# A change to a kernel

A Trainium2 kernel in raw Bass. Each change is traced through the code before it is run; then its result is given, and at the end why.

## The inputs

From the reference program:

~~~python
D_MODEL = 1024
BATCH = 1
SEQ = 512
DEPTH = 1
GRID_W = 64
NA_WIDTH = D_MODEL // 2
NA_HEADS = 8
NA_HEAD_DIM = NA_WIDTH // NA_HEADS
WIN_ROWS_MAX = 8
WIN_COLS = 16
POOL_WIDTH = D_MODEL - NA_WIDTH
POOL_WINDOWS = (2, 4, 8, 16)
POOL_GROUPS = len(POOL_WINDOWS)
POOL_GROUP_DIM = POOL_WIDTH // POOL_GROUPS
MIX_WIDTH = NA_WIDTH + POOL_WIDTH
IN_WIDTH = 3 * NA_WIDTH + POOL_WIDTH
D_FF = -(-8 * D_MODEL // (3 * 256)) * 256
EPS = 1e-6
HEAD_DIM = 64
N_HEADS = 8
N_KV_HEADS = 2
GROUP = N_HEADS // N_KV_HEADS
WINDOW = 128
BLOCK = 128
ATTN_SCALE = HEAD_DIM ** -0.5
ATTN_WIDTH = N_HEADS * HEAD_DIM
KV_WIDTH = N_KV_HEADS * HEAD_DIM
CONV_GROUPS = 8
CONV_WIDTH = CONV_GROUPS * 64
CONV_K = 3
IN_WIDTH_2 = ATTN_WIDTH + 2 * KV_WIDTH + 3 * CONV_WIDTH + 2 * D_MODEL
D_FF_2 = 2816
FFN_CONV_K = 3
NORM_EPS = 1e-5
_drawn_inputs = setup_inputs
def setup_inputs(seed=0):
    out = dict(first_inputs(seed))
    for name, value in second_inputs(seed + 1).items():
        if name != "x":
            out[name + "_2"] = value
    return out
def setup_inputs(seed=0):
    import zlib
    import numpy as np
    out = dict(_drawn_inputs(seed))
    spreads = {}
    factors = {'norm1_g': 3.579,
     'q_norm_g': 8.0,
     'k_norm_g': 8.0,
     'rpb': 5.164,
     'pool_scale': 4.05,
     'norm2_g': 3.542,
     'mix_norm_2': 3.828,
     'b_in_2': 3.375,
     'sinks_2': 64.0,
     'ffn_norm_2': 23.24,
     'final_norm_2': 7.721}
    for name, (base, spread) in spreads.items():
        noise = np.random.default_rng([zlib.crc32(name.encode()), seed]).standard_normal(out[name].shape)
        drawn = base * np.exp(spread * noise) if base else spread * noise
        out[name] = __import__('jax').numpy.asarray(drawn.astype(out[name].dtype))
    for name, factor in factors.items():
        out[name] = (out[name] * factor).astype(out[name].dtype)
    return out
~~~

## The kernel

This version passes the check below. Parts that the changes do not touch are left out, as marked.

~~~python
from contextlib import ExitStack
import concourse.bass as bass
from concourse import mybir
ALU = mybir.AluOpType
ACT = mybir.ActivationFunctionType
F32 = mybir.dt.float32
F32R = mybir.dt.float32r
AX_X = mybir.AxisListType.X
P = 128
MASKED = -1e30
def two_blocks(
    nc, x, norm1_g, w_in, q_norm_g, k_norm_g, rpb, w_pool, pool_scale, w_out, norm2_g, w_gate, w_up,
    w_down, mix_norm_2, w_in_2, b_in_2, sinks_2, conv_w_2, w_attn_branch_2, w_conv_branch_2,
    w_out_2, ffn_norm_2, w_up_2, ffn_conv_w_2, w_down_2, final_norm_2, out,
):
    T, D = x.shape[1], x.shape[2]
    KC = D // P
    NT = T // P
    F = w_gate.shape[2]
    FC = F // P
    assert (T, D, F, w_up_2.shape[2]) == (512, 1024, 2816, 2 * F)
    HALF = KC * P
    GROUPS = [(g, min(KC, FC - g)) for g in range(0, FC, KC)]
    HEADS, HD = 8, 64
    GRID = 64
    ROWS = T // GRID
    RB, CB = rpb.shape[2], rpb.shape[3]
    UNITS = 16
    IN1 = 0
    OUT1 = IN1 + 2 * D // 256
    FFN1 = OUT1 + D // 256
    FFN_PANELS = FC + len(GROUPS) * D // 256
    IN2 = FFN1 + FFN_PANELS
    MIX2 = IN2 + 9
    OUT2 = MIX2 + 2 * KC
    FFN2 = OUT2 + D // 256
    PANELS = FFN2 + FFN_PANELS
    with ExitStack() as ctx:
        def sb(name, shape, dt=F32):
            return ctx.enter_context(nc.sbuf_tensor(name, shape, dt))
        def sem(name):
            return ctx.enter_context(nc.semaphore(name))
        ps = ctx.enter_context(nc.psum_tensor("ps", [P, 8, 512], F32))
# ... lines 44 to 73 left out
        mid = sb("mid", [P, 14400])
        vec_of = {}
        vec_loads = []
        V_ROWS = [0, 0, 0]
        def vector_rows(name, tile, src):
            vec_of[name] = sum(V_ROWS[:tile]) + V_ROWS[tile]
            vec_loads.append((tile, V_ROWS[tile], src))
            V_ROWS[tile] += src.shape[0]
# ... lines 82 to 88 left out
        Q_ROW = V_ROWS[0]
        V_ROWS[0] += 2
        taps = ffn_conv_w_2[0].rearrange("t (r c) -> t r c", c=P)
        FR = 2 * FC
# ... lines 93 to 95 left out
        NV = sum(V_ROWS)
        vec = sb("vec", [P, NV])
        def col(name, i=0):
            return vec[:, bass.ds(vec_of[name] + i, 1)]
# ... lines 100 to 106 left out
        PAD = 8
        U = T + 2 * PAD
# ... lines 109 to 112 left out
        BR = 256
# ... lines 114 to 123 left out
        CZ = T + 4
# ... lines 125 to 144 left out
        mm_done = sem("mm_done")
        evacuated = sem("evacuated")
# ... lines 147 to 167 left out
        qk_inverted = sem("qk_inverted")
        qk_ready = sem("qk_ready")
        v_turned = sem("v_turned")
        v_ready = sem("v_ready")
# ... lines 172 to 181 left out
        heads_hi = sem("heads_hi")
        heads_ready = sem("heads_ready")
        pads_cleared = sem("pads_cleared")
        win_step = sem("win_step")
# ... lines 186 to 193 left out
        tap_vec = sem("tap_vec")
        conv_gated = sem("conv_gated")
        conv_hi = sem("conv_hi")
        conv_ready = sem("conv_ready")
        gate_done = sem("gate_done")
        mix_step = sem("mix_step")
# ... lines 200 to 213 left out
        def chunk(t, k):
            return t[:, bass.ds(k * T, T)]
        def low_of(t):
            return t.bitcast(F32)
        def bank(n, m):
            return ps[:, (2 * (n % 2) if n >= 0 else 6) + m, :]
        def static(n):
            return isinstance(n, int)
        def ffn_plan(base):
            plan, n = [], base
            for f0, nf in GROUPS:
                plan.append((n, n + nf, f0, nf))
                n += nf + D // 256
            return plan
        LAG = 3
        SPAN = UNITS + LAG
        def beside(first, count, units):
            steps = [(n, m, k) for n in range(first, first + count) for m in range(2)
                     for k in range(0, KC, 2)]
            cut = [len(steps) * u // units for u in range(units + 1)]
            return [steps[a:b] for a, b in zip(cut, cut[1:])] + [[] for _ in range(SPAN - units)]
        BESIDE1 = beside(IN1 + 6, 2, 12)
        BESIDE2 = beside(IN2 + 4, 5, 15)
        IN2_ORDER = (0, 1, 2, 3, 5, 7, 6, 8, 4)
        CONV_PART = {IN2 + 3: (0, 0), IN2 + 4: (1, 0), IN2 + 5: (2, 0),
                     IN2 + 6: (1, 1), IN2 + 7: (2, 1), IN2 + 8: (0, 1)}
        def ends(part):
            return [u for u, steps in enumerate(BESIDE2) for n, m, k in steps
                    if CONV_PART[n][0] == part and k == KC - 2]
        CX_END, CB_END = ends(2), [0, 0] + ends(0)
        CONV_AT = [(x + 1, x + 2, max(x + 3, y + 1), max(x + 3, y + 1) + 1) for x, y in zip(CX_END, CB_END)]
        POOL_AT = {4: 0, 7: 1, 10: 2, 13: 3}
        def probs(p, u):
            return p[:, u % 4, :] if u % 4 < 2 else sq[:, u % 4 - 2, :]
        def unit1(u):
            return u // 2, ((3, 0) if u % 2 == 0 else (1, 2))
        def keys1(b):
            return (b - 1, b) if b else (0, 3)
        def unit2(u):
            return u // 2, ((0, 1) if u % 2 == 0 else (2, 3))
        def inner(ap):
            return ap.rearrange("p (w x) -> p w x", x=GRID)[:, :, 8:56].rearrange("p w (b c) -> p b w c", c=16)
        def border(ap):
            return ap.rearrange("p (w e c) -> p w e c", e=8, c=8)[:, :, 0:8:7, :]
        def rows_up(ap, dim):
            dims = [list(d) for d in ap.ap]
            offset = ap.offset + (ROWS - 1) * dims[dim][0]
            dims[dim][0] = -dims[dim][0]
            return bass.AP(ap.tensor, offset, dims)
        def inner_q(ap):
            return rows_up(ap[:, P:T].rearrange("p (b c w) -> p b w c", b=3, c=16), 2)
        def border_q(ap):
            return rows_up(ap[:, 0:P].rearrange("p (e c w) -> p w e c", e=2, c=8), 1)
        def by_chunk(ap):
            return ap.rearrange("p (w j c) -> p j w c", j=4, c=16)
        def twice(ap):
            return bass.AP(ap.tensor, ap.offset, [list(ap.ap[0]), [0, 2], list(ap.ap[-1])])
        block = ctx.enter_context(nc.Block())
        @block.sync
        def _(sp):
            for t in range(NT):
                sp.dma_start(x_in[:, t, :], x[0, t * P:(t + 1) * P, :]).then_inc(x_landed[t], 16)
            def load(n, s, srcs, chunks=KC):
                for m, src in enumerate(srcs):
                    if not static(n) or n >= 2:
                        sp.wait_ge(w_lo_ready, 2 * n + m - 3)
                    sp.dma_start(
                        w_stage[:, s, m * HALF:(m + 1) * HALF].rearrange("p (k c) -> p k c", c=P)[:, 0:chunks, :],
                        src.rearrange("(k p) c -> p k c", p=P)).then_inc(w_landed[s][m], 16)
            def cols(w, c):
                return w[:, bass.ds(c, P)]
            def load_pairs(n0, panels, w, c0):
                with sp.Fori(0, panels // 2) as i:
                    for j in range(2):
                        c = c0 + i * 512 + j * 256
                        load(n0 + 2 * i + j, (n0 + j) % 2, [cols(w, c), cols(w, c + P)],
                             w.shape[0] // P)
            def load_ffn(base, w_g, w_u, up0, w_d):
                for n0, nd, f0, nf in ffn_plan(base):
                    with sp.Fori(0, nf // 2) as i:
                        for j in range(2):
                            c = i * 256 + (f0 + j) * P
                            load(n0 + 2 * i + j, (n0 + j) % 2, [cols(w_g, c), cols(w_u, c + up0)])
                    load_pairs(nd, D // 256, w_d[f0 * P:(f0 + nf) * P, :], 0)
            for n in range(2):
                load(IN1 + n, n % 2, [cols(w_in[0], n * 256), cols(w_in[0], n * 256 + P)])
            for tile, r, src in vec_loads[1:]:
                sp.dma_start(vec_rows[r:r + src.shape[0], tile, :], src).then_inc(vec_landed, 16)
# ... lines 302 to 307 left out
            for n in range(2, 4):
                load(IN1 + n, n % 2, [cols(w_in[0], n * 256), cols(w_in[0], n * 256 + P)])
            sp.wait_ge(bias_cleared, 1)
            run = (ROWS - 1) * CB + 16
# ... lines 312 to 316 left out
            sp.dma_start(w_pool_sb[:, :, :], w_pool[0].rearrange("g c d -> c g d")).then_inc(pool_w_landed, 16)
            load_pairs(IN1 + 4, 4, w_in[0], 1024)
            load_pairs(OUT1, D // 256, w_out[0], 0)
            load_ffn(FFN1, w_gate[0], w_up[0], 0, w_down[0])
            for i, p in enumerate(IN2_ORDER):
                load(IN2 + i, (IN2 + i) % 2, [cols(w_in_2[0], 256 * p), cols(w_in_2[0], 256 * p + P)])
            with sp.Fori(0, KC) as i:
                c = i * P
                load(MIX2 + 2 * i, MIX2 % 2,
                     [cols(w_attn_branch_2[0], c), cols(w_conv_branch_2[0], c)], 4)
                load(MIX2 + 2 * i + 1, (MIX2 + 1) % 2,
                     [cols(w_in_2[0], c + 2304), cols(w_in_2[0], c + 2304 + D)])
            load_pairs(OUT2, D // 256, w_out_2[0], 0)
# ... lines 330 to 336 left out
        def _(pool):
            def select(ap, in_, base, pattern, mult, cmp=ALU.is_ge, fill=MASKED):
                return pool.affine_select(out=ap, in_=in_, compare_op=cmp, fill=fill, base=base,
                                          pattern=pattern, channel_multiplier=mult)
            def low_part(n, s):
                for m in range(2):
                    pool.wait_ge(w_hi_ready, 2 * n + m + 1)
                    c = slice(m * HALF, (m + 1) * HALF)
                    pool.tensor_tensor(w_lo[:, s, c], w_stage[:, s, c], low_of(w_hi[:, s, c]),
                                       ALU.subtract).then_inc(w_lo_ready, 1)
# ... lines 347 to 390 left out
            select(mask2[:, 0, P:2 * P], mask2[:, 0, P:2 * P], 0, [[-1, P]], 1).then_inc(mask_ready, 1)
            with pool.Fori(3, PANELS // 2) as i:
                for j in range(2):
                    low_part(2 * i + j, j)
            low_part(PANELS - 1, (PANELS - 1) % 2)
        @block.scalar
        def _(act):
            tile, r, src = vec_loads[0]
            act.dma_start(vec_rows[r:r + src.shape[0], tile, :], src).then_inc(norm1_landed, 16)
            def wait_apart(signal, value):
                act.wait_ge(signal, value)
                act.sem_inc(waits_passed, 1)
            def high_part(n, s, m):
                act.wait_ge(w_landed[s][m], 8 * n - 8 * s + 16)
                if not static(n) or n >= 2:
                    act.wait_ge(mm_done, 2 * n + m - 3)
                c = slice(m * HALF, (m + 1) * HALF)
                act.activation(w_hi[:, s, c], w_stage[:, s, c], ACT.Copy).then_inc(w_hi_ready, 1)
            def ahead(n, s, blocks=(0, 1)):
                if not static(n) or n + 2 < PANELS:
                    for m in blocks:
                        high_part(n + 2, s, m)
            def norm_chunk(r, m, par, gain):
                act.activation(chunk(h_hi, m), chunk(xT, m), ACT.Copy, scale=col(gain, m)).then_inc(x_scaled, 1)
                if r or m >= 2:
                    wait_apart(sq_added, KC * r + m - 1)
                act.activation(sq[:, par, :], chunk(xT, m), ACT.Square).then_inc(x_squared, 1)
            def norm_root(r):
                act.wait_ge(norm_summed, r + 1)
                e = 0 if r < 2 else 1
                act.activation(rms[:, :], ps[:, 4, :], ACT.Sqrt, scale=1.0 / D,
                               bias=eps[:, e:e + 1]).then_inc(norm_rooted, 1)
            act.wait_ge(const_step, 3)
            act.wait_ge(norm1_ready, 1)
            for m in range(KC):
                act.wait_ge(x_ready, m + 1)
                act.activation(chunk(h_hi, m), chunk(xT, m), ACT.Copy, scale=col("norm1", m)).then_inc(x_scaled, 1)
                if m in (1, 2):
                    high_part(0, 0, m - 1)
            high_part(1, 1, 0)
            high_part(1, 1, 1)
            for m in range(KC):
                act.activation(chunk(sq_start, m), chunk(xT, m), ACT.Square).then_inc(x_squared, 1)
            def qk_squares(n):
                for c in (2 * n, 2 * n + 1):
                    act.wait_ge(evacuated, c + 1)
                    if c >= 2:
                        act.wait_ge(qk_summed, c - 1)
                    act.activation(p1[:, c % 2, :], (q1 if c < 4 else k1)[:, c % 4, :],
                                   ACT.Square).then_inc(qk_squared, 1)
            def qk_roots(n):
                for c in (2 * n, 2 * n + 1):
                    act.wait_ge(qk_summed, c + 1)
                    if c >= 2:
                        act.wait_ge(qk_ready, c - 1)
                    act.activation(pt1[:, c % 2, :], ps[:, 5 + c % 2, :], ACT.Sqrt,
                                   scale=1.0 if c < 4 else 1.0 / HD,
                                   bias=eps[:, 2:3] if c < 4 else eps[:, 0:1]).then_inc(qk_rooted, 1)
# ... lines 449 to 458 left out
            def exps(u, p):
                act.wait_ge(scores_read, u + 1)
                for i in range(2):
                    q = probs(p, u)[:, i * 256:(i + 1) * 256]
                    act.activation(q, q, ACT.Exp, scale=-1.0, bias=neg_max[:, u % 2, i:i + 1],
                                   accum_out=exp_sum[:, u % 2, i:i + 1]).then_inc(exp_done, 1)
            def copy_pt(u, pt):
                act.wait_ge(probs_turned, u + 1)
                if u >= 2:
                    act.wait_ge(pv_done, u - 1)
                act.activation(pt[:, u % 2, :], ps[:, 6, :], ACT.Copy).then_inc(pt_ready, 1)
            for u in range(SPAN):
                if u < UNITS:
                    exps(u, p1)
                if 2 <= u < UNITS + 2:
                    copy_pt(u - 2, pt1)
                if u >= 6 and u % 4 == 2:
# ... lines 476 to 478 left out
                    act.activation(border(chunk(g_hi, a)), border_q(ps[:, 7, :]), ACT.Copy).then_inc(heads_hi, 1)
                for n, m, k in BESIDE1[u]:
                    if k == KC - 2:
                        ahead(n, n % 2, [m])
                if u in POOL_AT:
                    g = POOL_AT[u]
                    act.wait_ge(pool_mm, g + 1)
                    act.activation(chunk(g_hi, 4 + g), ps[:, g, :], ACT.Copy, scale=col("pool", g))\
                       .then_inc(pool_hi, 1)
            def update_norm(n0, r, gain):
                with act.Fori(0, 2) as i:
                    for j in range(2):
                        n = n0 + 2 * i + j
                        for e in range(2):
                            m = 4 * i + 2 * j + e
                            if gain != "final":
                                ahead(n, (n0 + j) % 2, [e])
                            wait_apart(evacuated, 2 * n + e + 1)
                            if gain == "final":
                                act.activation(chunk(yT, m), chunk(xT, m), ACT.Copy, scale=col(gain, m))\
# ... lines 499 to 503 left out
            def ffn(base, r, second):
                done = FC if second else 0
                for gi, (n0, nd, f0, nf) in enumerate(ffn_plan(base)):
                    if gi == 0:
                        norm_root(r)
                    with act.Fori(0, nf // 2) as i:
                        for j in range(2):
                            n = n0 + 2 * i + j
                            f = done + f0 + j + 2 * i
                            gate, up = (f_cv if second else f_in)[:, j, 0:T], (f_cv if second else f_in)[:, 2 + j, 0:T]
                            ahead(n, (n0 + j) % 2)
                            wait_apart(evacuated, 2 * n + 1)
                            if second:
                                c = f0 + j + 2 * i
                                act.activation(gate, f_in[:, j, 2:2 + T], ACT.Copy,
                                               scale=col("fconv2", c)).then_inc(f_tap_act, 1)
                                wait_apart(evacuated, 2 * n + 2)
                                act.activation(up, f_in[:, 2 + j, 2:2 + T], ACT.Copy,
                                               scale=col("fconv2", c + FC)).then_inc(f_tap_act, 1)
# ... lines 523 to 525 left out
                            act.activation(chunk(g_hi, 2 * i + j), up, ACT.Copy).then_inc(f_hi, 1)
                    if gi < len(GROUPS) - 1:
                        with act.Fori(0, 2) as i:
                            for j in range(2):
                                ahead(nd + 2 * i + j, (nd + j) % 2)
                    elif not second:
                        update_norm(nd, 2, "mix")
                    else:
                        ahead(nd, nd % 2)
                        ahead(nd + 1, (nd + 1) % 2)
                        update_norm(nd, 4, "final")
            update_norm(OUT1, 1, "norm2")
            ffn(FFN1, 1, False)
            def add_bias(ap, n, m, b):
                act.wait_ge(evacuated, 2 * n + m + 1)
                act.activation(ap, ap, ACT.Identity, bias=col("b_in", b)).then_inc(in2_biased, 1)
            norm_root(2)
            for n in range(3):
                ahead(IN2 + n, (IN2 + n) % 2)
                for m in range(2):
                    j = 2 * n + m
                    add_bias(q2[:, j, :] if j < 4 else (k2[:, 0, :] if j == 4 else v2_t), IN2 + n, m, j)
            ahead(IN2 + 3, (IN2 + 3) % 2)
            for u in range(SPAN):
                g = UNITS + u
                if u < UNITS:
                    exps(g, p2)
                    act.activation(exp_sink[:, g % 2, :], neg_max[:, g % 2, :], ACT.Exp,
                                   bias=sink[:, u // 2:u // 2 + 1]).then_inc(sink_done, 1)
                if 2 <= u < UNITS + 2:
                    copy_pt(g - 2, pt2)
                if u >= 6 and u % 4 == 2:
                    a = (u - 6) // 4
                    act.wait_ge(pv_done, UNITS + 4 * a + 4)
                    act.activation(chunk(g_hi, a), ps[:, 7, :], ACT.Copy).then_inc(heads_hi, 1)
                for c, at in enumerate(CONV_AT):
                    if u == at[0]:
                        act.wait_ge(cz_ready, c + 1)
                        act.activation(cy[:, c % 2, :], cz[:, c % 2, 2:2 + T], ACT.Copy,
                                       scale=col("conv", 8 + c)).then_inc(tap_act, 1)
                    elif u == at[2]:
                        act.wait_ge(conv_gated, c + 1)
                        act.activation(chunk(g_hi, 4 + c), cy[:, c % 2, :], ACT.Copy).then_inc(conv_hi, 1)
                for n, m, k in BESIDE2[u]:
                    if k == KC - 2:
                        ahead(n, n % 2, [m])
# ... lines 572 to 574 left out
            def gate_pair(m):
                for e in range(2):
                    wait_apart(evacuated, 2 * MIX2 + 4 * m + 3 + e)
                    act.activation(gates[:, e, :], gates[:, e, :], ACT.Sigmoid,
                                   bias=col("b_in", 18 + KC * e + m)).then_inc(gate_done, 1)
            def merged_high(m):
                act.wait_ge(mix_step, 3 * m + 3)
                act.activation(chunk(g_hi, m), chunk(merged, m), ACT.Copy).then_inc(merged_hi, 1)
            with act.Fori(0, KC - 1) as i:
                ahead(MIX2 + 2 * i, MIX2 % 2)
                gate_pair(i)
                ahead(MIX2 + 1 + 2 * i, (MIX2 + 1) % 2)
            ahead(OUT2 - 2, OUT2 % 2)
            for m in range(KC - 1):
# ... lines 589 to 603 left out
        def _(dve):
            def take_in(n, m, par, out):
                dve.wait_ge(mm_done, 2 * n + m + 1)
                dve.tensor_tensor(out, bank(par, m), rs[:, :], ALU.mult).then_inc(evacuated, 1)
            def add_squares(r, m, squares):
                dve.wait_ge(x_squared, KC * r + m + 1)
                if not static(m) or m:
                    dve.wait_ge(sq_added, KC * r + m)
                dve.wait_ge(sum_cleared, r + 1)
                dve.tensor_tensor(sq_sum[:, :], sq_sum[:, :], squares, ALU.add).then_inc(sq_added, 1)
            def x_low(r, m, gain):
                dve.wait_ge(x_scaled, KC * r + m + 1)
                dve.scalar_tensor_tensor(chunk(h_lo, m), chunk(xT, m), col(gain, m),
                                         low_of(chunk(h_hi, m)), ALU.mult, ALU.subtract)\
                   .then_inc(h_ready, 1)
            def norm_low(r, m, par, gain):
                x_low(r, m, gain)
                add_squares(r, m, sq[:, par, :])
            def norm_factor(r):
                dve.wait_ge(norm_rooted, r + 1)
                dve.reciprocal(rs[:, :], rms[:, :]).then_inc(rs_ready, 1)
                dve.memset(sq_sum[:, :], 0.0).then_inc(sum_cleared, 1)
                dve.wait_ge(rs_ready, r + 1)
# ... lines 627 to 642 left out
            def qk_take(n):
                for m in range(2):
                    c = 2 * n + m
                    if c >= 4:
                        take_in(n, m, n, k1[:, c - 4, :])
                        continue
                    dve.wait_ge(mm_done, c + 1)
                    b = bank(n or -1, m)
                    dve.tensor_tensor(inner_q(q1[:, c, :]), inner(b), inner(rs[:, :]), ALU.mult)
                    dve.tensor_tensor(border_q(q1[:, c, :]), border(b), border(rs[:, :]),
                                      ALU.mult).then_inc(evacuated, 1)
            def qk_norm(n):
                for c in (2 * n, 2 * n + 1):
                    dve.wait_ge(qk_rooted, c + 1)
                    dve.reciprocal(pt1[:, c % 2, :], pt1[:, c % 2, :]).then_inc(qk_inverted, 1)
                    dve.wait_ge(qk_inverted, c + 1)
                    x_ = (q1 if c < 4 else k1)[:, c % 4, :]
                    dve.scalar_tensor_tensor(x_, x_, col("q" if c < 4 else "k"), pt1[:, c % 2, :],
                                             ALU.mult, ALU.mult).then_inc(qk_ready, 1)
            def v_take(n):
                for m in range(2):
                    a = 2 * (n - 4) + m
                    if a >= 2:
                        dve.wait_ge(v_turned, a - 1)
                    dve.wait_ge(mm_done, 2 * n + m + 1)
                    dve.tensor_tensor(v_t[:, m, 0:T].rearrange("p (j w c) -> p j w c", j=4, c=16),
                                      by_chunk(bank(n, m)), by_chunk(rs[:, :]), ALU.mult).then_inc(evacuated, 1)
            def v_copy(a):
                dve.wait_ge(v_turned, a + 1)
                dve.tensor_copy(v1[:, :, a * P:(a + 1) * P],
                                ps[:, 6 + a % 2, :].rearrange("p (j c) -> p j c", j=4)).then_inc(v_ready, 1)
# ... lines 674 to 688 left out
            def negated_scores(u, p, tables, factor, bound):
                for i, table in enumerate(tables):
                    c = slice(i * 256, (i + 1) * 256)
                    ins = dve.tensor_tensor_reduce(
                        out=probs(p, u)[:, c], in0=ps[:, 4 + u % 2, c], in1=table, scale=-factor,
                        scalar=bound, op0=ALU.add, op1=ALU.min, accum_out=neg_max[:, u % 2, i:i + 1])
                ins.then_inc(scores_read, 1)
# ... lines 696 to 704 left out
            v_take(5)
            def pool_sums(n, m):
                g = 2 * (n - 6) + m
                if g >= 2:
                    dve.wait_ge(pool_mm, g - 1)
                body = u_pad[:, m, PAD:PAD + T]
                take_in(n, m, n, body)
                dve.wait_ge(evacuated, 2 * n + m + 1)
                src, n_in = u_pad[:, m, :], U
                for k in range(g + 1):
                    d = 1 << k
                    o = win[:, k % 2, 0:n_in - d]
                    dve.tensor_tensor(o, src[:, 0:n_in - d], src[:, d:n_in], ALU.add).then_inc(win_step, 1)
                    dve.wait_ge(win_step, steps_before(g) + k + 1)
                    src, n_in = win[:, k % 2, :], n_in - d
            def pool_means(g):
                m = g % 2
                body = u_pad[:, m, PAD:PAD + T]
                w = 1 << g
                sums = win[:, m, PAD - w:PAD - w + T]
                def ends(ap):
                    return ap.rearrange("p (b x) -> p b x", x=8)[:, 0:64:63, :]
                dve.tensor_tensor(edge[:, m, :, :], ends(sums), inv_edge[:, g, :, :], ALU.mult).then_inc(win_step, 1)
                dve.wait_ge(win_step, steps_before(g) + g + 2)
                dve.tensor_tensor(edge[:, m, :, :], edge[:, m, :, :], ends(body), ALU.subtract).then_inc(win_step, 1)
                dve.wait_ge(win_step, steps_before(g) + g + 3)
                dve.scalar_tensor_tensor(body, sums, 0.5 / w, body, ALU.mult, ALU.subtract).then_inc(win_step, 1)
                dve.wait_ge(win_step, steps_before(g) + g + 4)
                dve.tensor_copy(ends(body), edge[:, m, :, :]).then_inc(pool_in, 1)
            def steps_before(g):
                return sum(4 + i for i in range(g))
            for u in range(SPAN):
# ... lines 737 to 741 left out
                    at = [bias[:, (2 * h + s) * 256:(2 * h + s + 1) * 256] for s in range(2)]
                    negated_scores(u, p1, [at[b == 0] for b in bs], 1.0, -4 * MASKED)
                if u == 0:
                    v_copy(2)
                    v_copy(3)
                    dve.memset(u_pad[:, :, 0:PAD], 0.0)
                    dve.memset(u_pad[:, :, PAD + T:U], 0.0).then_inc(pads_cleared, 1)
                    dve.wait_ge(pads_cleared, 1)
                    dve.wait_ge(edge_ready, 1)
                if 1 <= u <= UNITS:
                    normalise(u - 1, p1)
                if u >= 6 and u % 4 == 2:
                    a = (u - 6) // 4
                    dve.wait_ge(heads_hi, a + 1)
                    dve.tensor_tensor(inner(chunk(g_lo, a)), inner_q(ps[:, 7, :]),
                                      inner(low_of(chunk(g_hi, a))), ALU.subtract)
                    dve.tensor_tensor(border(chunk(g_lo, a)), border_q(ps[:, 7, :]),
                                      border(low_of(chunk(g_hi, a))), ALU.subtract).then_inc(heads_ready, 1)
                if u + 1 in POOL_AT:
                    pool_means(POOL_AT[u + 1])
                for n, m, k in BESIDE1[u]:
                    if k == KC - 2:
                        pool_sums(n, m)
                if u in POOL_AT:
                    g = POOL_AT[u]
                    dve.wait_ge(pool_hi, g + 1)
                    dve.scalar_tensor_tensor(chunk(g_lo, 4 + g), ps[:, g, :], col("pool", g),
                                             low_of(chunk(g_hi, 4 + g)), ALU.mult, ALU.subtract)\
                       .then_inc(pool_ready, 1)
            def update(n, e, par, m):
                dve.wait_ge(mm_done, 2 * n + e + 1)
                dve.tensor_tensor(chunk(xT, m), chunk(xT, m), bank(par, e), ALU.add).then_inc(evacuated, 1)
            def update_norm(n0, r, gain):
                with dve.Fori(0, 2) as i:
                    for j in range(2):
                        n = n0 + 2 * i + j
                        for e in range(2):
                            update(n, e, n0 + j, 4 * i + 2 * j + e)
                        for e in range(2):
                            dve.wait_ge(evacuated, 2 * n + e + 1)
                            if gain == "final":
                                add_squares(r, 4 * i + 2 * j + e, sq[:, e, :])
                            else:
                                norm_low(r, 4 * i + 2 * j + e, e, gain)
            def ffn(base, r, second):
                done = FC if second else 0
                norm_factor(r)
                for gi, (n0, nd, f0, nf) in enumerate(ffn_plan(base)):
                    with dve.Fori(0, nf // 2) as i:
                        for j in range(2):
                            n = n0 + 2 * i + j
# ... lines 793 to 796 left out
                            if second:
                                c = f0 + j + 2 * i
                                for tap in range(2):
                                    for e in range(2):
# ... lines 801 to 803 left out
                                        else:
                                            dve.wait_ge(evacuated, 2 * n + e + 1)
                                            dve.wait_ge(f_tap_act, 2 * (f - FC) + e + 1)
                                        dve.scalar_tensor_tensor(
# ... lines 808 to 811 left out
                            else:
                                dve.wait_ge(evacuated, 2 * n + 2)
                            t = f_cv if second else f_in
                            gate, up = t[:, j, 0:T], t[:, 2 + j, 0:T]
# ... lines 816 to 818 left out
                            dve.tensor_tensor(chunk(g_lo, 2 * i + j), up, low_of(chunk(g_hi, 2 * i + j)),
                                              ALU.subtract).then_inc(f_ready, 1)
                    if gi < len(GROUPS) - 1:
                        with dve.Fori(0, 2) as i:
                            for j in range(2):
                                for e in range(2):
# ... lines 825 to 831 left out
            for n in range(3):
                for m in range(2):
                    j = 2 * n + m
                    take_in(IN2 + n, m, IN2 + n, q2[:, j, :] if j < 4 else (k2[:, 0, :] if j == 4 else v2_t))
            dve.wait_ge(in2_biased, 5)
            dve.tensor_copy(k2[0:HD, 1, :], k2[HD:P, 0, :])
            dve.tensor_copy(k2[HD:P, 1, :], k2[0:HD, 0, :]).then_inc(k2_ready, 1)
            for m in range(2):
                take_in(IN2 + 3, m, IN2 + 3, cb[:, m, :])
            dve.wait_ge(v_turned, 5)
            dve.tensor_copy(v2[:, :, :], ps[:, 6, :].rearrange("p (n c) -> p n c", n=4)).then_inc(v_ready, 1)
            dve.wait_ge(pads_cleared, 2)
            dve.wait_ge(mask_ready, 1)
            def conv_stage(c, stage):
                m, y = c % 2, cy[:, c % 2, :]
                if stage == 0:
                    dve.wait_ge(in2_biased, 6 + c + 1)
                    dve.scalar_tensor_tensor(cz[:, m, 2:2 + T], cc[:, c, :], col("b_in", 10 + c), cx[:, m, :],
                                             ALU.add, ALU.mult).then_inc(cz_ready, 1)
                elif stage == 1:
                    dve.wait_ge(cz_ready, c + 1)
                    dve.wait_ge(tap_act, c + 1)
                    for tap in range(2):
                        if tap:
                            dve.wait_ge(tap_vec, 2 * c + 1)
                        dve.scalar_tensor_tensor(y, cz[:, m, 1 - tap:1 - tap + T], col("conv", 4 * (1 - tap) + c), y,
                                                 ALU.mult, ALU.add).then_inc(tap_vec, 1)
                elif stage == 2:
                    dve.wait_ge(tap_vec, 2 * c + 2)
                    dve.scalar_tensor_tensor(y, cb[:, c, :], col("b_in", 6 + c), y, ALU.add, ALU.mult)\
                       .then_inc(conv_gated, 1)
                else:
                    dve.wait_ge(conv_hi, c + 1)
                    dve.wait_ge(conv_gated, c + 1)
                    dve.tensor_tensor(chunk(g_lo, 4 + c), y, low_of(chunk(g_hi, 4 + c)), ALU.subtract)\
                       .then_inc(conv_ready, 1)
            for u in range(SPAN):
                g = UNITS + u
                if u < UNITS:
                    h, bs = unit2(u)
                    dve.wait_ge(scores_done, g + 1)
                    dve.wait_ge(probs_turned, g - 3)
                    negated_scores(g, p2, [mask2[:, int(b > 0), :] for b in bs], HD ** -0.5,
                                   neg_sink[:, h:h + 1])
                if 1 <= u <= UNITS:
                    normalise(g - 1, p2)
                if u >= 6 and u % 4 == 2:
                    a = (u - 6) // 4
                    dve.wait_ge(heads_hi, 4 + a + 1)
                    dve.tensor_tensor(chunk(g_lo, a), ps[:, 7, :], low_of(chunk(g_hi, a)), ALU.subtract)\
                       .then_inc(heads_ready, 1)
                for c, at in enumerate(CONV_AT):
                    if u in at:
                        conv_stage(c, at.index(u))
                for n, m, k in BESIDE2[u]:
                    if k == KC - 2:
                        part, half = CONV_PART[n]
                        take_in(n, m, n, (cb[:, 2 * half + m, :], cc[:, 2 * half + m, :], cx[:, m, :])[part])
            def take_branches(m):
                n = MIX2 + 2 * m
                for e in range(2):
                    dve.wait_ge(mm_done, 2 * n + e + 1)
                    dve.tensor_copy(branch[:, e, :], bank(MIX2, e)).then_inc(evacuated, 1)
            def merge(m):
                n = MIX2 + 2 * m + 1
                for e in range(2):
                    take_in(n, e, MIX2 + 1, gates[:, e, :])
                for e in range(2):
                    dve.wait_ge(gate_done, 2 * m + e + 1)
                    dve.tensor_tensor(branch[:, e, :], branch[:, e, :], gates[:, e, :], ALU.mult).then_inc(mix_step, 1)
                dve.wait_ge(mix_step, 3 * m + 2)
                dve.tensor_tensor(chunk(merged, m), branch[:, 0, :], branch[:, 1, :], ALU.add).then_inc(mix_step, 1)
                dve.wait_ge(mix_step, 3 * m + 3)
            def merged_low(m):
                dve.wait_ge(merged_hi, m + 1)
                dve.tensor_tensor(chunk(g_lo, m), chunk(merged, m), low_of(chunk(g_hi, m)), ALU.subtract)\
                   .then_inc(merged_ready, 1)
            with dve.Fori(0, KC - 1) as i:
                take_branches(i)
                merge(i)
# ... lines 912 to 928 left out
        def _(pe):
            def step(par, blocks, k, operands, first, last, banks=None):
                for m in blocks:
                    x_hi, x_lo = operands(m, k)
                    w = slice(m * HALF + k * P, m * HALF + (k + 1) * P)
                    wh, wl = w_hi[:, par, w], w_lo[:, par, w]
                    for i, (a, b) in enumerate(((wh, x_hi), (wh, x_lo), (wl, x_hi))):
                        ins = pe.matmul(bank(par if banks is None else banks, m), a, b, start=first and i == 0, stop=last and i == 2)
                    if last:
                        ins.then_inc(mm_done, 1)
            def open_block(n, m):
                pe.wait_ge(w_lo_ready, 2 * n + m + 1)
                if not static(n) or n >= 2:
                    pe.wait_ge(evacuated, 2 * n + m - 3)
            def of(hi, lo):
                return lambda m, k: (hi[:, k * T:(k + 1) * T], lo[:, k * T:(k + 1) * T])
            H, G = of(h_hi, h_lo), of(g_hi, g_lo)
            def panel(n, par, operands, ready=None, base=0, order=range(KC)):
                order = list(order)
                for blocks in ([(0, 1)] if ready is not None else [(0,), (1,)]):
                    for m in blocks:
                        open_block(n, m)
                    for a, k in enumerate(order):
                        if ready is not None:
                            pe.wait_ge(ready, base + k + 1)
                        step(par % 2, blocks, k, operands, a == 0, a == len(order) - 1)
            def norm_sum(r):
                pe.wait_ge(sq_added, KC * (r + 1))
                pe.matmul(ps[:, 4, :], ones[:, :], sq_sum[:, :], start=True, stop=True).then_inc(norm_summed, 1)
# ... lines 958 to 968 left out
            def qk_sum(n):
                for c in (2 * n, 2 * n + 1):
                    pe.wait_ge(qk_squared, c + 1)
                    if c >= 2:
                        pe.wait_ge(qk_rooted, c - 1)
                    pe.matmul(ps[:, 5 + c % 2, :], head_ones[:, :], p1[:, c % 2, :], start=True, stop=True)\
                      .then_inc(qk_summed, 1)
            def turn_v(a):
                pe.wait_ge(evacuated, 2 * (4 + a // 2) + a % 2 + 1)
                if a == 0:
                    pe.wait_ge(qk_rooted, 8)
                if a >= 2:
                    pe.wait_ge(v_ready, a - 1)
                for j in range(4):
                    ins = pe.transpose(ps[:, 6 + a % 2, j * P:(j + 1) * P], v_t[:, a % 2, j * P:(j + 1) * P], ident[:, :])
                ins.then_inc(v_turned, 1)
            def block(n, m):
                open_block(n, m)
                for k in range(KC):
                    step(n % 2, [m], k, H, k == 0, k == KC - 1)
# ... lines 989 to 994 left out
            block(1, 0)
            pe.wait_ge(vec_landed, 16 * (len(vec_loads) + 4))
            at = 0
            for tile, rows in enumerate(V_ROWS):
# ... lines 999 to 1003 left out
            pe.wait_ge(const_step, 4)
            panel(2, 2, H)
            qk_sum(0)
            for n in (3, 4):
# ... lines 1008 to 1019 left out
            def turn_probs(u, p):
                pe.wait_ge(probs_ready, u + 1)
                if u:
                    pe.wait_ge(pt_ready, u)
                for j in range(4):
                    ins = pe.transpose(ps[:, 6, j * P:(j + 1) * P], probs(p, u)[:, j * P:(j + 1) * P], ident[:, :])
                ins.then_inc(probs_turned, 1)
            def values(u, h, bs, pt, value, keys):
                pe.wait_ge(pt_ready, u + 1)
                if u % 4 == 0 and u:
                    pe.wait_ge(heads_ready, u // 4)
                rows = slice(HD * (h % 2), HD * (h % 2) + HD)
                for i, b in enumerate(bs):
                    seen = [(s, j) for s, j in enumerate(keys(b)) if j >= 0]
                    for s, j in seen:
                        ins = pe.matmul(ps[rows, 7, b * P:(b + 1) * P], value(h, j),
                                        pt[:, u % 2, (2 * i + s) * P:(2 * i + s + 1) * P],
                                        start=(s, j) == seen[0], stop=(s, j) == seen[-1])
                ins.then_inc(pv_done, 1)
            def beside_unit(steps):
                for n, m, k in steps:
                    if k == 0:
                        open_block(n, m)
                    for kk in (k, k + 1):
                        step(n % 2, [m], kk, H, kk == 0, kk == KC - 1)
            pe.wait_ge(qk_ready, 8)
            for u in range(SPAN):
                if u < UNITS:
                    h, bs = unit1(u)
                    if u >= 2:
                        pe.wait_ge(scores_read, u - 1)
                    r = slice(HD * (h % 2), HD * (h % 2) + HD)
                    for i, b in enumerate(bs):
                        keys = by_chunk(k1[r, h // 2, :])
                        keys = keys[:, b - 1:b + 1] if b else keys[:, 0:4:3]
                        ins = pe.matmul(ps[:, 4 + u % 2, i * 256:(i + 1) * 256],
                                        q1[r, h // 2, b * P:(b + 1) * P], keys, start=True, stop=True)
                    ins.then_inc(scores_done, 1)
                beside_unit(BESIDE1[u])
                if u == 0:
                    turn_v(2)
                    turn_v(3)
                    pe.wait_ge(pool_w_landed, 16)
                if u in POOL_AT:
                    g = POOL_AT[u]
                    pe.wait_ge(pool_in, g + 1)
                    pe.matmul(ps[:, g, :], w_pool_sb[:, g, :], u_pad[:, g % 2, PAD:PAD + T], start=True,
                              stop=True).then_inc(pool_mm, 1)
                if 2 <= u < UNITS + 2:
                    if u == 2:
                        pe.wait_ge(v_ready, 4)
                    turn_probs(u - 2, p1)
                if u >= LAG:
                    values(u - LAG, *unit1(u - LAG), pt1, lambda h, j: v1[:, j, h * HD:(h + 1) * HD], keys1)
            def panels(n0, pairs, operands, order=None, first=0):
                order = list(order or range(KC))
                with pe.Fori(first, pairs) as i:
                    for j in range(2):
                        panel(n0 + 2 * i + j, n0 + j, operands, order=order)
            pe.wait_ge(pool_ready, 4)
            for m in range(2):
                open_block(OUT1, m)
            for a, k in enumerate([4, 5, 6, 7, 0, 1, 2, 3]):
                if k == 0:
                    pe.wait_ge(heads_ready, 3)
                if k == 3:
                    pe.wait_ge(heads_ready, 4)
                step(0, (0, 1), k, G, a == 0, a == KC - 1)
            panel(OUT1 + 1, 1, G)
            panels(OUT1, 2, G, first=1)
            def ffn(base, r, done):
                for gi, (n0, nd, f0, nf) in enumerate(ffn_plan(base)):
                    if gi == 0:
                        panel(n0, n0, H, h_ready, KC * r)
                        norm_sum(r)
                        panel(n0 + 1, n0 + 1, H)
                    panels(n0, nf // 2, H, first=0 if gi else 1)
                    panel(nd, nd, G, f_ready, done + f0, range(nf))
                    panel(nd + 1, nd + 1, G, order=range(nf))
                    panels(nd, 2, G, range(nf), first=1)
            ffn(FFN1, 1, 0)
            panel(IN2, IN2, H, h_ready, 2 * KC)
            norm_sum(2)
            panel(IN2 + 1, IN2 + 1, H)
            panel(IN2 + 2, IN2 + 2, H)
            for m in range(2):
                open_block(IN2 + 3, m)
                for k in range(KC):
                    step((IN2 + 3) % 2, [m], k, H, k == 0, k == KC - 1)
            pe.wait_ge(in2_biased, 6)
            for j in range(4):
                ins = pe.transpose(ps[:, 6, j * P:(j + 1) * P], v2_t[:, j * P:(j + 1) * P], ident[:, :])
            ins.then_inc(v_turned, 1)
            pe.wait_ge(k2_ready, 1)
            for u in range(SPAN):
                g = UNITS + u
                if u < UNITS:
                    h, bs = unit2(u)
                    pe.wait_ge(scores_read, g - 1)
                    r = slice(HD * (h % 2), HD * (h % 2) + HD)
                    keys = k2[r, 0 if h // 4 == h % 2 else 1, :]
                    for i, b in enumerate(bs):
                        kk = keys[:, (b - 1) * P:(b + 1) * P] if b else twice(keys[:, 0:P])
                        ins = pe.matmul(ps[:, 4 + g % 2, i * 256:(i + 1) * 256],
                                        q2[r, h // 2, b * P:(b + 1) * P], kk, start=True, stop=True)
                    ins.then_inc(scores_done, 1)
                beside_unit(BESIDE2[u])
                if 2 <= u < UNITS + 2:
                    if u == 2:
                        pe.wait_ge(v_ready, 5)
                    turn_probs(g - 2, p2)
                if u >= LAG:
                    values(g - LAG, *unit2(u - LAG), pt2,
                           lambda h, j: v2[:, j, h // 4 * HD:(h // 4 + 1) * HD], lambda b: (b - 1, b))
            pe.wait_ge(heads_ready, 8)
            pe.wait_ge(conv_ready, 4)
            def branches(n):
                for m in range(2):
                    open_block(n, m)
                    for k in range(4):
                        step(MIX2 % 2, [m], k, lambda m, k: G(m, 4 * m + k), k == 0, k == 3)
            with pe.Fori(0, KC) as i:
                branches(MIX2 + 2 * i)
                panel(MIX2 + 2 * i + 1, MIX2 + 1, H)
            panel(OUT2, OUT2, G, merged_ready)
            panel(OUT2 + 1, OUT2 + 1, G)
            panels(OUT2, 2, G, first=1)
            ffn(FFN2, 3, FC)
            def turn_y(t):
                for k in range(KC):
                    ins = pe.transpose(ps[:, 2 * (t % 3) + k // 4, (k % 4) * P:(k % 4 + 1) * P],
                                       yT[:, k * T + t * P:k * T + (t + 1) * P], ident[:, :])
                ins.then_inc(y_turned, 1)
            pe.wait_ge(y_scaled, KC)
            pe.wait_ge(evacuated, 2 * PANELS)
            turn_y(0)
            pe.wait_ge(sq_added, 5 * KC)
            for t in range(NT):
                ins = pe.matmul(ps[:, 6, t:t + 1], sq_sum[:, t * P:(t + 1) * P], ones[:, 0:1], start=True, stop=True)
            ins.then_inc(norm_summed, 1)
# ... lines 1160 to 1164 left out
_INS = ["x", "norm1_g", "w_in", "q_norm_g", "k_norm_g", "rpb", "w_pool", "pool_scale", "w_out", "norm2_g",
# ... lines 1166 to 1168 left out
def kernel(**inputs):
    import numpy as np
    import concourse.bacc as bacc
    from concourse.bass_utils import run_bass_kernel_spmd
    nc = bacc.Bacc("TRN2", target_bir_lowering=False, num_devices=1)
    arrays, args = {}, []
    for name in _INS:
        a = np.ascontiguousarray(inputs[name])
        arrays["in_" + name] = a
        args.append(nc.dram_tensor("in_" + name, a.shape, mybir.dt.from_np(a.dtype), kind="ExternalInput").ap())
    shape = inputs["x"].shape
    args.append(nc.dram_tensor("out_0", shape, F32, kind="ExternalOutput").ap())
# ... lines 1181 to 1184 left out
~~~

## The check

Each version is built for the chip and then run in the instruction-level simulator with its race detector on. The run must end, and the outputs must be finite and agree with the reference within bounds. A version can fail by a data race, a semaphore race, a deadlock, NaN or inf, wrong values, a read of memory that it has not written, or a refusal by the build. The simulator fills memory that was never written with NaN and refuses most reads of bytes that still belong to an earlier tile.

## Change 1, to the kernel above

~~~diff
--- before.py
+++ after.py
@@ -232,8 +232,11 @@
                      for k in range(0, KC, 2)]
             cut = [len(steps) * u // units for u in range(units + 1)]
             return [steps[a:b] for a, b in zip(cut, cut[1:])] + [[] for _ in range(SPAN - units)]
-        BESIDE1 = beside(IN1 + 6, 2, 12)
-        BESIDE2 = beside(IN2 + 4, 5, 15)
+        steps1 = [s for steps in beside(IN1 + 6, 2, 1) for s in steps]
+        BESIDE1 = [steps1[:4]] + [steps1[4 + 12 * u // 10:4 + 12 * (u + 1) // 10] for u in range(10)]
+        BESIDE1 += [[] for _ in range(SPAN - len(BESIDE1))]
+        AFTER = 2
+        BESIDE2 = beside(IN2 + 4, 5, SPAN) + [[] for _ in range(AFTER)]
         IN2_ORDER = (0, 1, 2, 3, 5, 7, 6, 8, 4)
         CONV_PART = {IN2 + 3: (0, 0), IN2 + 4: (1, 0), IN2 + 5: (2, 0),
                      IN2 + 6: (1, 1), IN2 + 7: (2, 1), IN2 + 8: (0, 1)}
@@ -242,7 +245,7 @@
                     if CONV_PART[n][0] == part and k == KC - 2]
         CX_END, CB_END = ends(2), [0, 0] + ends(0)
         CONV_AT = [(x + 1, x + 2, max(x + 3, y + 1), max(x + 3, y + 1) + 1) for x, y in zip(CX_END, CB_END)]
-        POOL_AT = {4: 0, 7: 1, 10: 2, 13: 3}
+        SUMS_AT, MEANS_AT, POOL_AT = {0: 0, 4: 1, 7: 2, 11: 3}, {2: 0, 5: 1, 8: 2, 12: 3}, {3: 0, 6: 1, 9: 2, 13: 3}
         def probs(p, u):
             return p[:, u % 4, :] if u % 4 < 2 else sq[:, u % 4 - 2, :]
         def unit1(u):
@@ -425,8 +428,8 @@
             for m in range(KC):
                 act.wait_ge(x_ready, m + 1)
                 act.activation(chunk(h_hi, m), chunk(xT, m), ACT.Copy, scale=col("norm1", m)).then_inc(x_scaled, 1)
-                if m in (1, 2):
-                    high_part(0, 0, m - 1)
+                if m < 2:
+                    high_part(0, 0, m)
             high_part(1, 1, 0)
             high_part(1, 1, 1)
             for m in range(KC):
@@ -546,7 +549,7 @@
                     j = 2 * n + m
                     add_bias(q2[:, j, :] if j < 4 else (k2[:, 0, :] if j == 4 else v2_t), IN2 + n, m, j)
             ahead(IN2 + 3, (IN2 + 3) % 2)
-            for u in range(SPAN):
+            for u in range(SPAN + AFTER):
                 g = UNITS + u
                 if u < UNITS:
                     exps(g, p2)
@@ -757,11 +760,10 @@
                                       inner(low_of(chunk(g_hi, a))), ALU.subtract)
                     dve.tensor_tensor(border(chunk(g_lo, a)), border_q(ps[:, 7, :]),
                                       border(low_of(chunk(g_hi, a))), ALU.subtract).then_inc(heads_ready, 1)
-                if u + 1 in POOL_AT:
-                    pool_means(POOL_AT[u + 1])
-                for n, m, k in BESIDE1[u]:
-                    if k == KC - 2:
-                        pool_sums(n, m)
+                if u in MEANS_AT:
+                    pool_means(MEANS_AT[u])
+                if u in SUMS_AT:
+                    pool_sums(IN1 + 6 + SUMS_AT[u] // 2, SUMS_AT[u] % 2)
                 if u in POOL_AT:
                     g = POOL_AT[u]
                     dve.wait_ge(pool_hi, g + 1)
@@ -858,6 +860,7 @@
                                                  ALU.mult, ALU.add).then_inc(tap_vec, 1)
                 elif stage == 2:
                     dve.wait_ge(tap_vec, 2 * c + 2)
+                    dve.wait_ge(evacuated, 2 * (IN2 + (8 if c >= 2 else 3)) + m + 1)
                     dve.scalar_tensor_tensor(y, cb[:, c, :], col("b_in", 6 + c), y, ALU.add, ALU.mult)\
                        .then_inc(conv_gated, 1)
                 else:
@@ -865,7 +868,7 @@
                     dve.wait_ge(conv_gated, c + 1)
                     dve.tensor_tensor(chunk(g_lo, 4 + c), y, low_of(chunk(g_hi, 4 + c)), ALU.subtract)\
                        .then_inc(conv_ready, 1)
-            for u in range(SPAN):
+            for u in range(SPAN + AFTER):
                 g = UNITS + u
                 if u < UNITS:
                     h, bs = unit2(u)
@@ -1042,8 +1045,10 @@
                         open_block(n, m)
                     for kk in (k, k + 1):
                         step(n % 2, [m], kk, H, kk == 0, kk == KC - 1)
-            pe.wait_ge(qk_ready, 8)
             for u in range(SPAN):
+                if u == 0:
+                    beside_unit(BESIDE1[u])
+                    pe.wait_ge(qk_ready, 8)
                 if u < UNITS:
                     h, bs = unit1(u)
                     if u >= 2:
@@ -1055,8 +1060,9 @@
                         ins = pe.matmul(ps[:, 4 + u % 2, i * 256:(i + 1) * 256],
                                         q1[r, h // 2, b * P:(b + 1) * P], keys, start=True, stop=True)
                     ins.then_inc(scores_done, 1)
-                beside_unit(BESIDE1[u])
-                if u == 0:
+                if u:
+                    beside_unit(BESIDE1[u])
+                else:
                     turn_v(2)
                     turn_v(3)
                     pe.wait_ge(pool_w_landed, 16)
@@ -1123,7 +1129,6 @@
                         ins = pe.matmul(ps[:, 4 + g % 2, i * 256:(i + 1) * 256],
                                         q2[r, h // 2, b * P:(b + 1) * P], kk, start=True, stop=True)
                     ins.then_inc(scores_done, 1)
-                beside_unit(BESIDE2[u])
                 if 2 <= u < UNITS + 2:
                     if u == 2:
                         pe.wait_ge(v_ready, 5)
@@ -1131,14 +1136,17 @@
                 if u >= LAG:
                     values(g - LAG, *unit2(u - LAG), pt2,
                            lambda h, j: v2[:, j, h // 4 * HD:(h // 4 + 1) * HD], lambda b: (b - 1, b))
-            pe.wait_ge(heads_ready, 8)
-            pe.wait_ge(conv_ready, 4)
+                beside_unit(BESIDE2[u])
             def branches(n):
                 for m in range(2):
+                    if static(n):
+                        pe.wait_ge((heads_ready, conv_ready)[m], (8, 4)[m])
                     open_block(n, m)
                     for k in range(4):
                         step(MIX2 % 2, [m], k, lambda m, k: G(m, 4 * m + k), k == 0, k == 3)
-            with pe.Fori(0, KC) as i:
+            branches(MIX2)
+            panel(MIX2 + 1, MIX2 + 1, H)
+            with pe.Fori(1, KC) as i:
                 branches(MIX2 + 2 * i)
                 panel(MIX2 + 2 * i + 1, MIX2 + 1, H)
             panel(OUT2, OUT2, G, merged_ready)
~~~

### Trace

1. Hunks in order.
   - `BESIDE1`/`BESIDE2` get a new split. `AFTER = 2` appends two empty lists to the second. This moves the steps of panels 6, 7 and 50..54 (banks 0..3, `mm_done`, `evacuated`).
   - `SUMS_AT`, `MEANS_AT` and `POOL_AT` place the pool work (`u_pad`, `win`, `edge`, `win_step`, `pool_in`, `pool_mm`).
   - The start of ACT places `high_part(0, 0, m)` after m = 0 and 1 (`w_hi`).
   - The second loops of ACT and DVE run 21 units.
   - DVE pool work follows the tables.
   - Conv stage 2 gains a wait on `evacuated`.
   - PE issues `BESIDE1[0]` before the `qk_ready` wait.
   - PE issues `BESIDE2[u]` after `values`.
   - The first `branches` and panel 56 are peeled. The waits on `heads_ready` 8 and `conv_ready` 4 split over m.

2. Constants: IN1=0, OUT1=8, FFN1=12, IN2=46, MIX2=55, OUT2=71, PANELS=109, SPAN=19. `steps1` has 16 steps. `BESIDE1[0]` is (6,0) whole. The cuts 12u//10 are 0,1,2,3,4,6,7,8,9,10,12. So (6,1) runs in units 1..4, (7,0) in 5..7 and (7,1) in 8..10. All 16 steps appear once, and the list has 11+8=19 entries.

3. Early ACT copy: could `high_part(0, 0, 0)` block the x chunks? It waits `w_landed[0][0]` at 16. SP issues that load with no wait for n < 2 and after only the x loads. `w_hi_ready` is still raised in order 1, 2, 3, 4. No cycle arises from the printed lines.

4. PE at u=0: does (6,0) need anything that follows scores(0)? `open_block(6,0)` waits `w_lo_ready` 13 and `evacuated` 9. The latter is v_take(4) block 0, and DVE issues it before `v_take(5)` and before its loop. `w_lo_ready` 13 needs high_part(6,0), which is `ahead(4)`. ACT's loop supplies only panels 8 and 9, so 6 and 7 are prepared in lines 449-458 (left out) before exps(0). Pool takes low_part(6) first in `Fori(3, ...)`, and the earlier version also needed it before turn_v(2). The bank is 0, last holding panel 4. Sums of squares sit in banks 5 and 6, and `qk_ready` 8 still precedes the score write to bank 4. `turn_v(2)` and `turn_v(3)` keep their place after the scores.

5. DVE at u=0: negated_scores, v_copy(2), v_copy(3), pads, `edge_ready`, then pool_sums(6,0) waiting `mm_done` 13, which PE reached before scores(0). It used to run at u=2. Could it overwrite something still in use? The definitions of `u_pad` and `win` are left out. By then `v_turned` 4 has passed, so `v_t` is read out, and `scores_done` 1 implies `qk_ready` 8, so the q/k norm temporaries are dead too. The pads of `u_pad` were already written here.

6. Block ends against sums: ends 0, 4, 7, 10; `SUMS_AT` 0, 4, 7, 11. Panels: 6+0//2=6 m0, 6 m1, 7 m0, 7 m1. `win_step` per group is g+1 sums and 3 means, total g+4. The order is sums0, means0, sums1, means1, sums2, means2, sums3, means3, as `steps_before` 0, 4, 9, 15 requires. sums(2) rewrites `u_pad[:,0]` at DVE u=7 after `pool_mm` 1 (PE u=3). sums(3) at u=11 needs `pool_mm` 2 (PE u=6). `edge[:,0]` is rewritten in means(2), after `pool_mm` 1, which implies `pool_in` 1.

7. Pool matmuls. PE at u=3, 6, 9, 13 waits `pool_in` 1..4, issued at DVE u=2, 5, 8, 12. Does DVE u=2 depend on PE u=3? It needs scores_done 3 and exps(1), both earlier (lines 737-741 and part of `normalise` are left out, but their counts in u did not change). ACT at u=3 runs copy_pt(1), which PE supplies by turn_probs(1) after the pool matmul; probs_ready 2 came at DVE u=2. Then `pool_hi` 1 lets DVE go on. At u=6 the heads copy needs pv_done from values(3), which PE issues in unit 6, needing pt_ready 4 from ACT u=5. Banks: pool g writes bank g, whose panel block was read by sums(g); panels 8 and 9 come after `pool_ready` 4.

8. ACT's `ahead` in the first loop: high_part(8,0) at u=0 waits `mm_done` 13; (8,1) at 4 waits 14; (9,0) at 7 waits 15; (9,1) at 10 waits 16. Each is met by PE in the same unit before anything depending on that copy.

9. `BESIDE2`: 40 steps over 19 units. Blocks end in units 1,3 (50), 5,7 (51), 9,11 (52), 13,15 (53), 17,18 (54). The length is 19+0+2=21, matching both loops. `CX_END` = [5,7,13,15], `CB_END` = [0,0,17,18]. `CONV_AT` = (6,7,8,9), (8,9,10,11), (14,15,18,19), (16,17,19,20). The last index is 20, inside `range(21)`. In units 19 and 20 no `u % 4 == 2` branch fires.

10. Conv counts. `tap_vec`: c2 raises 5, 6 at u=15 and c3 7, 8 at u=17; stage 2 waits 6 and 8. The new wait reads 2*49+m+1 = 99, 100 for c<2, past already, and 109 for c2 (taken at u=17, used at 18), 110 for c3 (taken at 18, used at 19). It adds an order and cannot block. `cz[:,0]` is rewritten at u=14, after tap_act 1 and tap_vec 2. `cx[:,0]` is rewritten at u=13, after stage 0 of c0 (u=6) whose `cz_ready` was waited. At u=19 DVE runs c2 stage 3 (conv_hi 3, ACT u=18) then c3 stage 2; ACT u=19 waits conv_gated 4. Lines 572-574 are left out; the cx biases there fall in unit 5, 7, 13, 15 if tied to the block ends, one or more before their stage 0.

11. Does the PE order (values before beside) close a loop? At u=18 PE issues turn_v-free work: values(31) gives pv_done 32, ACT raises heads_hi 8, DVE heads_ready 8, conv stage 2, then take_in(54,1) on mm_done 110. `open_block(52,0)` falls in unit 8 and needs high_part(52,0), ACT u=1. `open_block(54,1)` in unit 17 needs ACT u=11. DVE's take_in at the end of a unit waits only on PE in that unit, whose waits were raised one unit earlier.

12. Peeled `branches(55)`: `static(55)` is true. m=0 reads G chunks 0..3 after heads_ready 8; m=1 reads chunks 4..7 after conv_ready 4. This matches `G(m, 4 * m + k)`. open_block waits evacuated 107 and 108 (panel 53, banks 2 and 3). Panel 56 waits 109 and 110, banks 0 and 1. `Fori(1, KC)` covers 57..70, so 16 panels remain.

13. Can early `mm_done` 111 harm DVE's `branch[:, 0]` copy? It is issued after unit 20 on DVE. ACT's reads of `cy` are closed by conv_hi 4; only DVE's own last read in stage 3 could overlap, in one FIFO queue, and only if the hidden layout shares those bytes. `branch[:, 1]` and `gates` come after conv_ready 4.

14. Weighing: no printed line fails. The riskiest new access is the earlier write of `u_pad`/`win` at u=0, closed for `v_t` by `dve.wait_ge(v_turned, a + 1)` in v_copy(3). The `branch[:, 0]` overlap is next and rests on an unseen layout. A pass is the forecast.

Verdict before the run: it passes the check (chance of passing: 85 in 100).

### Result

The version passed the check.

## Why change 1 passed

A near version failed with a data race:

~~~text
RaceCondition: Single-core race (core 0)
READ(mid) without proper synchronization with prior op WRITE(mid) which is DVE instruction #546, but this READ is only synchronized with DVE instructions through #544.
Prior Instruction I-4421 : DVE TensorTensor wait:S[mm_done]>=109 out=[dt.float32@mid_set+7168:[[14400, 128], [1, 512]]] in=[dt.float32@ps_set:[[4096, 128], [1, 512]], dt.float32@rs_set:[[512, 128], [1, 512]]] op=AluOpType.mult  update:S[evacuated]++1
[cut]
~~~

From that version to this one:

~~~diff
--- before.py
+++ after.py
@@ -246,5 +246,5 @@
         CX_END, CB_END = ends(2), [0, 0] + ends(0)
         CONV_AT = [(x + 1, x + 2, max(x + 3, y + 1), max(x + 3, y + 1) + 1) for x, y in zip(CX_END, CB_END)]
-        POOL_AT = {3: 0, 6: 1, 10: 2, 13: 3}
+        SUMS_AT, MEANS_AT, POOL_AT = {0: 0, 4: 1, 7: 2, 11: 3}, {2: 0, 5: 1, 8: 2, 12: 3}, {3: 0, 6: 1, 9: 2, 13: 3}
         def probs(p, u):
             return p[:, u % 4, :] if u % 4 < 2 else sq[:, u % 4 - 2, :]
@@ -761,9 +761,8 @@
                     dve.tensor_tensor(border(chunk(g_lo, a)), border_q(ps[:, 7, :]),
                                       border(low_of(chunk(g_hi, a))), ALU.subtract).then_inc(heads_ready, 1)
-                if u + 1 in POOL_AT:
-                    pool_means(POOL_AT[u + 1])
-                for n, m, k in BESIDE1[u]:
-                    if k == KC - 2:
-                        pool_sums(n, m)
+                if u in MEANS_AT:
+                    pool_means(MEANS_AT[u])
+                if u in SUMS_AT:
+                    pool_sums(IN1 + 6 + SUMS_AT[u] // 2, SUMS_AT[u] % 2)
                 if u in POOL_AT:
                     g = POOL_AT[u]
@@ -862,4 +861,5 @@
                 elif stage == 2:
                     dve.wait_ge(tap_vec, 2 * c + 2)
+                    dve.wait_ge(evacuated, 2 * (IN2 + (8 if c >= 2 else 3)) + m + 1)
                     dve.scalar_tensor_tensor(y, cb[:, c, :], col("b_in", 6 + c), y, ALU.add, ALU.mult)\
                        .then_inc(conv_gated, 1)
~~~

The easiest place to break is conv stage 2 for c = 2, now at u = 18. It reads `cb[:, c, :]`, which DVE itself wrote at the end of u = 17 in `take_in(54, 0)`.

The near version's prior instruction waits `S[mm_done]>=109`, which is 2*54+0+1, and multiplies `ps` by `rs` into `mid`: that `take_in`. The unnamed READ is likely stage 2. It is synchronized with DVE only through #544, while the write is #546. `dve.wait_ge(tap_vec, 2 * c + 2)` waits for 6, raised at u = 15, before the write.

The added `dve.wait_ge(evacuated, 2 * (IN2 + (8 if c >= 2 else 3)) + m + 1)` asks for 109 at c = 2 and 110 at c = 3, exactly the increments of those writes. Program order on VectorE does not suffice for this write and read. The message shows the checker's rule, and the Trainium skill's VectorE page says its DRAIN does not make a same-engine read-after-write safe.

In the older passing kernel the write fell at u = 13 and stage 2 at u = 14, with `normalise` between them. Its left-out waits likely gave the cover. `normalise` ends at u = 16, so nothing printed covers u = 18.

On a chip. No chip run of this version is shown, and a pass in the simulator leaves that open.

The trace in hindsight. The forecast was right, but the trace only partly reached the reason. Step 10 computed 109 and 110 correctly and said the wait "adds an order", yet never asked whether the `cb` read needed it. Step 14 named `u_pad`/`win` as the riskiest access instead.

Step 12 is false in "so 16 panels remain": `Fori(1, KC)` makes 7 trips of 2 panels, 57 to 70, so 14 remain.

Steps 3, 4, 5, 7, 10 and 13 leaned partly on left-out lines or layout. The pass settles, for the simulator, the doubts about the early `u_pad`/`win` writes and the `branch[:, 0]` overlap.

To carry over. When a software-pipelined stage moves past the units whose other work carried waits, recheck each read of a value the same VectorE wrote shortly before, and find a wait or an explicit drain that covers that very write.
